# A change to a kernel

A Trainium2 kernel in Tile for eight cores. Each change is traced through the code before it is run; then its result is given, and at the end why.

## The inputs

From the reference program:

~~~python
D_MODEL = 1024
BATCH = 1
SEQ = 256
DEPTH = 1
MOBA_HEADS = 8
MOBA_HEAD_DIM = 64
MOBA_WIDTH = MOBA_HEADS * MOBA_HEAD_DIM
MOBA_BLOCK = 256
MOBA_TOPK = 3
MOBA_Q_CHUNK = 16
ROPE_THETA = 10000.0
GLA_HEADS = 4
GLA_DK = D_MODEL // 4
GLA_DV = D_MODEL // 2
GLA_HEAD_K = GLA_DK // GLA_HEADS
GLA_HEAD_V = GLA_DV // GLA_HEADS
GLA_GATE_RANK = 16
GLA_GATE_NORM = 16.0
GLA_CHUNK = 64
N_BRANCH = 2
RMS_EPS = 1e-6
NEG_INF = -1e30
IN_SPLITS = (
    MOBA_WIDTH, MOBA_WIDTH, MOBA_WIDTH, MOBA_WIDTH,
    GLA_DK, GLA_DK, GLA_DV, GLA_DV,
    GLA_GATE_RANK,
    D_MODEL, D_MODEL,
)
N_IN = sum(IN_SPLITS)
kernel_name = "hybrid_moba_gla_gated_merge"
_drawn_inputs = setup_float32
def setup_float32(seed: int = 0) -> dict:
    key = jax.random.key(0)
    ks = jax.random.split(key, 11)
    nrm = jax.random.normal
    return {
        "x": nrm(ks[0], (BATCH, SEQ, D_MODEL), jnp.float32),
        "norm_in_g": 1.0 + 0.01 * nrm(ks[1], (DEPTH, D_MODEL), jnp.float32),
        "w_in": nrm(ks[2], (DEPTH, D_MODEL, N_IN), jnp.float32) * D_MODEL ** -0.5,
        "b_merge": 0.01 * nrm(ks[3], (DEPTH, N_BRANCH, D_MODEL), jnp.float32),
        "w_gla_fg2": nrm(ks[4], (DEPTH, GLA_GATE_RANK, GLA_DK), jnp.float32) * GLA_GATE_RANK ** -0.5,
        "b_gla_fg": 0.1 * nrm(ks[5], (DEPTH, GLA_DK), jnp.float32),
        "gla_norm_g": 1.0 + 0.01 * nrm(ks[6], (DEPTH, GLA_HEAD_V), jnp.float32),
        "w_proj_a": nrm(ks[7], (DEPTH, MOBA_WIDTH, D_MODEL), jnp.float32) * MOBA_WIDTH ** -0.5,
        "w_proj_b": nrm(ks[8], (DEPTH, GLA_DV, D_MODEL), jnp.float32) * GLA_DV ** -0.5,
        "w_out": nrm(ks[9], (DEPTH, D_MODEL, D_MODEL), jnp.float32) * D_MODEL ** -0.5,
        "norm_f_g": 1.0 + 0.01 * nrm(ks[10], (D_MODEL,), jnp.float32),
    }
def setup_float32(seed=0):
    import zlib
    import numpy as np
    out = dict(_drawn_inputs(seed))
    spreads = {}
    factors = {'norm_in_g': 8.0,
     'b_merge': 43.487,
     'b_gla_fg': 4.095,
     'gla_norm_g': 60.027,
     'norm_f_g': 34.052}
    for name, (base, spread) in spreads.items():
        noise = np.random.default_rng([zlib.crc32(name.encode()), seed]).standard_normal(out[name].shape)
        drawn = base * np.exp(spread * noise) if base else spread * noise
        out[name] = __import__('jax').numpy.asarray(drawn.astype(out[name].dtype))
    for name, factor in factors.items():
        out[name] = (out[name] * factor).astype(out[name].dtype)
    return out
def setup_inputs():
    return {k: jnp.asarray(v).astype(jnp.bfloat16) for k, v in setup_float32(0).items()}
~~~

## The kernel

This version passes the check below.

~~~python
import ml_dtypes
import numpy as np
import concourse.bass as bass
from concourse import mybir
F32 = mybir.dt.float32
BF = mybir.dt.bfloat16
U16 = mybir.dt.uint16
ACT = mybir.ActivationFunctionType
ALU = mybir.AluOpType
AX = mybir.AxisListType
GROUPS = [list(range(8))]
COLS8 = ("core_a", "core_b", "hbm")
HEAD4 = ("core_a", "core_b")
EMAX = 2.0**115
def input_shard_spec():
    return {
        "w_proj_a": (None, None, COLS8),
        "w_proj_b": (None, None, COLS8),
        "w_out": (None, None, COLS8),
        "b_merge": (None, None, COLS8),
        "w_gla_fg2": (None, None, HEAD4),
        "b_gla_fg": (None, HEAD4),
        "gla_norm_g": (None, "hbm"),
        "norm_f_g": (COLS8,),
    }
def _rope_tables():
    half = 32
    inv = 1.0 / (10000.0 ** (np.arange(half, dtype=np.float64) / half))
    ang = np.arange(256, dtype=np.float64)[None, :] * inv[:, None]
    cos, sin = np.cos(ang), np.sin(ang)
    c = np.concatenate([cos, cos], 0)
    s = np.concatenate([sin, -sin], 0)
    tab = np.stack([np.concatenate([c * 0.125, c], 0), np.concatenate([s * 0.125, s], 0)], 1)
    return tab.astype(ml_dtypes.bfloat16)
def kernel(tc, ins, outs):
    nc = tc.nc
    x, out = ins["x"][0], outs[0][0]
    rope = nc.inline_tensor(_rope_tables(), name="rope_tab")
    W = ins["w_in"][0].rearrange("(p k) n -> p k n", k=8)
    V, A, G, PE, SP = nc.vector, nc.scalar, nc.gpsimd, nc.tensor, nc.sync
    mm = PE.matmul
    with (
        tc.sbuf_pool(name="sb", bufs=1) as sb,
        tc.psum_pool(name="ps", bufs=8) as pp,
        tc.manual_schedule(),
    ):
        def ps(shape, dt=F32):
            return pp.tile(shape, dt, tag="ps", name="pst")
        def T(shape, dt, name):
            return sb.tile(shape, dt, name=name)
        OAB = [T([128, 8, 256], BF, f"OAB{j}") for j in range(2)]
        M = T([128, 8, 256], BF, "M")
        F = [T([128, 8, 256], BF, f"F{h}") for h in range(2)]
        SQ = T([128, 8, 2], F32, "SQ")
        xt = [T([128, 1024], BF, f"xt{i}") for i in range(2)]
        g_in = T([128, 8], BF, "g_in")
        w_gf = T([128, 8, 32], BF, "w_gf")
        w_gqk = T([128, 8, 128], BF, "w_gqk")
        w_mqk = T([128, 8, 128], BF, "w_mqk")
        w_gv = T([128, 8, 128], BF, "w_gv")
        w_mv = T([128, 8, 64], BF, "w_mv")
        w_gate = T([128, 8, 128], BF, "w_gate")
        w_ga = T([128, 8, 128], BF, "w_ga")
        w_gb = T([128, 8, 128], BF, "w_gb")
        rt = T([128, 2, 256], BF, "rt")
        cst = T([128, 2, 384], BF, "cst")
        wpab = T([128, 8, 128], BF, "wpab")
        wo = T([128, 8, 128], BF, "wo")
        xres = T([128, 2, 128], BF, "xres")
        wfg = T([128, 64], BF, "wfg")
        bfg = T([128, 64], BF, "bfg")
        gng = T([128, 1], BF, "gng")
        bm = T([128, 2], BF, "bm")
        gf = T([128, 128], BF, "gf")
        V.memset(wfg[:], 0.0)
        V.memset(w_gf[:, :, 16:32], 0.0)
        SP.dma_start(out=xt[0][:], in_=x[0:128, :])
        A.dma_start(out=g_in[:], in_=ins["norm_in_g"][0].rearrange("(p k) -> p k", k=8))
        A.dma_start(out=xt[1][:], in_=x[128:256, :])
        A.dma_start(out=bfg[:], in_=ins["b_gla_fg"][0].partition_broadcast(128))
        A.preload_act_table_set("natural_log_exp_and_others")
        pid = SP.partition_id()
        par = pid % 2
        head = pid // 2
        SP.dma_start(out=w_gf[:, :, 0:16], in_=W[:, :, 3584:3600])
        def wload(tile, specs):
            at = 0
            for off, n in specs:
                SP.dma_start(out=tile[:, :, at : at + n], in_=W[:, :, bass.ds(off, n)])
                at += n
        wload(w_gqk, [(head * 64 + 2048, 64), (head * 64 + 2304, 64)])
        wload(w_mqk, [(pid * 64, 64), (pid * 64 + 512, 64)])
        wload(w_gate, [(pid * 64 + 1536, 64), (pid * 64 + 3072, 64)])
        SP.dma_start(out=rt[:], in_=rope[:, :, :])
        wload(w_gv, [(pid * 64 + 2560, 64), (head * 128 + 64 - par * 64 + 2560, 64)])
        wload(w_mv, [(pid * 64 + 1024, 64)])
        SP.dma_start(out=gng[64:128, :], in_=ins["gla_norm_g"][0].rearrange("(p o) -> p o", o=1))
        SP.dma_start(out=bm[:], in_=ins["b_merge"][0].rearrange("b p -> p b"))
        wload(w_gb, [(pid * 128 + 4624, 128)])
        wload(w_ga, [(pid * 128 + 3600, 128)])
        SP.dma_start(out=gf[:], in_=ins["norm_f_g"][:].partition_broadcast(128))
        SP.dma_start(out=wpab[0:64], in_=ins["w_proj_a"][0].rearrange("(k p) n -> p k n", p=64))
        SP.dma_start(out=wpab[64:128], in_=ins["w_proj_b"][0].rearrange("(k p) n -> p k n", p=64))
        SP.dma_start(out=xres[:], in_=x.rearrange("(a p) d -> p a d", p=128)[:, :, bass.ds(pid * 128, 128)])
        w_out = ins["w_out"][0].rearrange("(k p) n -> p k n", p=128)
        ones = T([128, 128], BF, "ones")
        ident = T([128, 128], BF, "ident")
        onesf = T([128, 128], F32, "onesf")
        perm = T([128, 128], BF, "perm")
        tri = T([128, 128], BF, "tri")
        zero = T([128, 512], BF, "zero")
        V.memset(zero[:], 0.0)
        G.memset(ones[:], 1.0)
        G.affine_select(out=ident[:], in_=ones[:], pattern=[[-1, 128]], compare_op=ALU.is_equal, fill=0.0, base=0, channel_multiplier=1)
        for g in range(4):
            G.dma_start(out=wfg[32 * g : 32 * g + 16, :], in_=ins["w_gla_fg2"][0])
        V.memset(onesf[:], 1.0)
        epsb = T([128, 1], F32, "epsb")
        V.memset(epsb[:], 1e-6)
        eps64 = T([128, 1], F32, "eps64")
        V.memset(eps64[:], 64e-6)
        qb_ = T([64, 256], BF, "qb_")
        kb_ = T([64, 256], BF, "kb_")
        V.memset(qb_[:], 0.0)
        V.memset(kb_[:], 0.0)
        Ab = [T([128, 128], BF, f"Ab{t}") for t in range(3)]
        for t in (0, 2):
            V.memset(Ab[t][:], 0.0)
        vm = [T([128, 64], BF, f"vm{i}") for i in range(2)]
        def warm(n, w=512):
            t = ps([128, w])
            for _ in range(n):
                mm(t[:], zero[:, 0:128], zero[:, 0:w], start=True, stop=True, skip_group_check=True)
        warm(5)
        pv = perm[:].rearrange("p (b h i) -> p b h i", b=2, h=2)
        iv = ident[:].rearrange("p (b h i) -> p b h i", b=2, h=2)
        G.tensor_copy(pv[:, :, 0, :], iv[:, :, 1, :])
        G.tensor_copy(pv[:, :, 1, :], iv[:, :, 0, :])
        G.affine_select(out=tri[:], in_=zero[:, 0:128], pattern=[[-1, 128]], compare_op=ALU.is_ge, fill=-1e30, base=0, channel_multiplier=1)
        with tc.collective(replica_groups=GROUPS, shared_outs=[OAB[0][0:64], OAB[1][64:128], M[:], F[0][0:64], F[1][64:128], SQ[:]], sems=6) as cc:
            s1, s2, s3, s4, s5, s6 = cc.sems
            sel = G.affine_select
            cq, ck = cst[:, 0], cst[:, 1]
            mid = T([128, 128], BF, "mid")
            upto = cq[:, 256:384]
            past = ck[:, 256:384]
            def blk(ap, side, w):
                return ap.rearrange("p (n h w) -> p n h w", h=2, w=w)[:, :, side, :]
            def tri3(ap, w):
                return ap.rearrange("p (n w) -> p n w", w=w)
            sel(out=upto, in_=ones[:], pattern=[[1, 128]], compare_op=ALU.is_ge, fill=0.0, base=0, channel_multiplier=-1)
            sel(out=tri3(mid[:], 32), in_=tri3(ones[:], 32), pattern=[[32, 4], [0, 32]], compare_op=ALU.is_ge, fill=0.0, base=15, channel_multiplier=-1)
            G.tensor_tensor(cq[:, 0:128], upto, mid[:], ALU.subtract)
            G.tensor_tensor(ck[:, 0:128], mid[:], upto, ALU.subtract)
            sel(out=past, in_=ones[:], pattern=[[-1, 128]], compare_op=ALU.is_ge, fill=0.0, base=-1, channel_multiplier=1)
            for w, at in ((64, 128), (32, 192)):
                n = 64 // w
                sel(out=tri3(cq[:, at : at + 64], w), in_=blk(upto, 1, w), pattern=[[-2 * w, n], [0, w]], compare_op=ALU.is_ge, fill=0.0, base=-w, channel_multiplier=1)
                sel(out=tri3(ck[:, at : at + 64], w), in_=blk(past, 0, w), pattern=[[2 * w, n], [0, w]], compare_op=ALU.is_ge, fill=0.0, base=w - 1, channel_multiplier=-1)
            hT = T([128, 8, 256], BF, "hT")
            G8 = T([128, 8, 128], BF, "G8")
            ssq = T([128, 2], F32, "ssq")
            rstd = T([128, 2], F32, "rstd")
            lnx = T([128, 2], F32, "lnx")
            junk = T([128, 1024], BF, "junk")
            R = T([128, 256], F32, "R")
            dg = T([128, 2, 128], F32, "dg")
            rb = ps([128, 256])
            gfp = ps([128, 256])
            V.tensor_copy(G8[:], g_in[:].unsqueeze(2).to_broadcast([128, 8, 128]))
            for i in range(2):
                xv = xt[i][:].rearrange("t (p k) -> t k p", k=8)
                for h in range(2):
                    tp = ps([128, 4, 128], BF)
                    ks = slice(4 * h, 4 * h + 4)
                    for k in range(4):
                        PE.transpose(tp[:, k, :], xv[:, 4 * h + k, :], ident[:])
                    V.tensor_tensor(hT[:, ks, 128 * i : 128 * i + 128], tp[:], G8[:, ks], ALU.mult)
            A.activation(junk[:], xt[0][:], ACT.Square, accum_out=ssq[:, 0:1])
            A.activation(junk[:], xt[1][:], ACT.Square, accum_out=ssq[:, 1:2])
            A.activation(lnx[:], ssq[:], ACT.Ln, bias=epsb[:], scale=1.0 / 1024)
            A.activation(rstd[:], lnx[:], ACT.Exp, scale=-0.5)
            for i in range(2):
                A.mul(dg[:, i, :], ident[:], rstd[:, i : i + 1])
            gfT = T([128, 256], BF, "gfT")
            for i in range(2):
                tk = slice(128 * i, 128 * i + 128)
                for k in range(2):
                    for g in range(4):
                        mm(gfp[32 * g : 32 * g + 32, tk], w_gf[:, 2 * g + k, :], hT[:, 2 * g + k, tk], start=(k == 0), stop=(k == 1), tile_position=(0, 32 * g), skip_group_check=True)
            V.tensor_copy(gfT[:], gfp[:])
            def projT(w, n, between=None, at=4):
                t = ps([n, 256])
                for k in range(8):
                    if between and k == at:
                        between()
                    mm(t[:], w[:, k, :], hT[:, k, :], start=(k == 0), stop=(k == 7))
                return t
            def projN1(w, n, i, t=None):
                t = t or ps([128, n])
                for k in range(8):
                    mm(t[:], hT[:, k, 128 * i : 128 * i + 128], w[:, k, :], start=(k == 0), stop=(k == 7))
                return t
            gngf = T([128, 1], F32, "gngf")
            bmf = T([128, 2], F32, "bmf")
            zp = [ps([128, 64]) for _ in range(2)]
            def zmm():
                for i in range(2):
                    mm(zp[i][:], gfT[:, 128 * i : 128 * i + 128], wfg[:], start=True, stop=True)
                for i in range(2):
                    mm(rb[:, 128 * i : 128 * i + 128], onesf[:], dg[:, i, :], start=True, stop=True)
            gqkp = projT(w_gqk, 128, zmm)
            z = T([128, 2, 64], F32, "z")
            za = T([128, 2, 64], F32, "za")
            L = T([128, 2, 64], BF, "L")
            for i in range(2):
                V.scalar_tensor_tensor(z[:, i], zp[i][:], rstd[:, i : i + 1], bfg[:], ALU.mult, ALU.add)
            A.activation(za[:], z[:], ACT.Abs)
            V.tensor_copy(R[:], rb[:])
            V.tensor_scalar(z[:], z[:], 0.0, None, ALU.min)
            A.activation(za[:], za[:], ACT.Exp, scale=-1.0)
            A.activation(za[:], za[:], ACT.Ln, bias=1.0)
            gqk = T([128, 256], BF, "gqk")
            V.tensor_tensor(L[:], z[:], za[:], ALU.subtract)
            V.tensor_tensor(gqk[:], gqkp[:], R[:], ALU.mult)
            mqkp = projT(w_mqk, 128)
            mqk = T([128, 256], BF, "mqk")
            V.tensor_tensor(mqk[:], mqkp[:], R[:], ALU.mult)
            t12 = T([128, 2, 256], BF, "t12")
            El = T([128, 256], BF, "El")
            Ev = T([128, 384], BF, "Ev")
            Dl = ps([128, 256])
            Dv = ps([128, 384])
            sides = [slice(0, 64), slice(64, 128)]
            for i in range(2):
                for a, pr in enumerate(sides):
                    mm(Dl[pr, 128 * i : 128 * i + 128], L[:, i], cst[:, a, 0:128], start=True, stop=True)
            A.activation(El[:], Dl[:], ACT.Exp, scale=1.0 / 16)
            for i in range(2):
                for a, pr in enumerate(sides):
                    o = Dv[pr, 0:256].rearrange("p (l t w) -> p t l w", l=2, t=2)[:, i]
                    mm(o, L[:, i], cst[:, a, 128:256], start=True, stop=True)
            for a, pr in enumerate(sides):
                mm(Dv[pr, 256:384], L[:, 1 - a], cst[:, a, 256:384], start=True, stop=True)
            A.activation(Ev[:], Dv[:], ACT.Exp, scale=1.0 / 16)
            V.tensor_tensor(t12[:], mqk[:].unsqueeze(1).to_broadcast([128, 2, 256]), rt[:], ALU.mult)
            qkp = ps([128, 256])
            qkr = [T([64, 256], BF, f"qkr{s}") for s in range(2)]
            gtp = projT(w_gate, 128)
            mm(qkp[:], ident[:], t12[:, 0, :], start=True, stop=False)
            mm(qkp[:], perm[:], t12[:, 1, :], start=False, stop=True)
            Sp = [ps([128, 128 + 128 * i]) for i in range(2)]
            for i in range(2):
                mm(Sp[i][:, 128 * i : 128 * i + 128], ident[:], tri[:], start=True, stop=False, skip_group_check=True)
            gvp = [projN1(w_gv, 128, 0)]
            zg = T([128, 256], F32, "zg")
            eg = T([128, 256], F32, "eg")
            Gt = T([128, 256], F32, "Gt")
            for a in range(2):
                A.copy(qkr[a][:], qkp[sides[a], :])
            qr, kr = qkr
            ql = T([64, 256], BF, "ql")
            kl = T([64, 256], BF, "kl")
            qa_ = T([64, 128], BF, "qa_")
            ka_ = T([64, 128], BF, "ka_")
            qc_ = T([64, 128], BF, "qc_")
            kc_ = T([64, 128], BF, "kc_")
            def v4(ap, w, side):
                return ap.rearrange("p (n h w) -> p n h w", h=2, w=w)[:, :, side, :]
            def v3(ap, w):
                return ap.rearrange("p (n w) -> p n w", w=w)
            V.tensor_scalar(El[:], El[:], EMAX, 1.0 / EMAX, ALU.min, ALU.max)
            V.tensor_tensor(ql[:], El[0:64, :], gqk[0:64, :], ALU.mult)
            V.tensor_tensor(kl[:], El[64:128, :], gqk[64:128, :], ALU.mult)
            V.tensor_tensor(v4(qb_[:], 64, 1), v3(Ev[0:64, 0:128], 64), v4(gqk[0:64, :], 64, 1), ALU.mult)
            V.tensor_tensor(v4(kb_[:], 64, 0), v3(Ev[64:128, 0:128], 64), v4(gqk[64:128, :], 64, 0), ALU.mult)
            V.tensor_tensor(zg[:], gtp[:], R[:], ALU.mult)
            A.activation(eg[:], zg[:], ACT.Exp, scale=-1.0)
            V.tensor_tensor(v3(qc_[:], 32), v3(Ev[0:64, 128:256], 32), v4(gqk[0:64, :], 32, 1), ALU.mult)
            V.tensor_tensor(v3(kc_[:], 32), v3(Ev[64:128, 128:256], 32), v4(gqk[64:128, :], 32, 0), ALU.mult)
            G.tensor_tensor(qa_[:], Ev[0:64, 256:384], gqk[0:64, 128:256], ALU.mult)
            G.tensor_tensor(ka_[:], Ev[64:128, 256:384], gqk[64:128, 0:128], ALU.mult)
            G.tensor_copy(gngf[64:128, :], gng[64:128, :])
            G.tensor_copy(bmf[:], bm[:])
            for i in range(2):
                for j in range(i + 1):
                    mm(Sp[i][:, 128 * j : 128 * j + 128], qr[:, 128 * i : 128 * i + 128], kr[:, 128 * j : 128 * j + 128], start=False, stop=(j == i), skip_group_check=True)
            Ap = ps([128, 2, 128])
            Ao = ps([128, 128])
            mm(Ao[:], ka_[:], qa_[:], start=True, stop=True)
            mm(Ap[:, 0, :], kb_[:, 0:128], qb_[:, 0:128], start=True, stop=False, skip_group_check=True)
            mm(Ap[:, 1, :], kb_[:, 128:256], qb_[:, 128:256], start=False, stop=False, skip_group_check=True)
            for t in range(2):
                for j in range(2):
                    c = 32 * (2 * t + j)
                    mm(Ap[64 * j : 64 * j + 32, t, 64 * j + 32 : 64 * j + 64], kc_[:, c : c + 32], qc_[:, c : c + 32], start=False, stop=False, skip_group_check=True)
                for j in range(4):
                    c = 32 * (4 * t + j)
                    mm(Ap[32 * j : 32 * j + 32, t, 32 * j : 32 * j + 32], kl[:, c : c + 32], ql[:, c : c + 32], start=False, stop=(t == 1 and j == 3), skip_group_check=True)
            nmx = [T([128, 1], F32, f"nmx{i}") for i in range(2)]
            lsum = [T([128, 1], F32, f"lsum{i}") for i in range(2)]
            rl = [T([128, 1], F32, f"rl{i}") for i in range(2)]
            Pb = [T([128, 128 + 128 * i], BF, f"Pb{i}") for i in range(2)]
            def pexp(i):
                A.activation(Pb[i][:], Sp[i][:], ACT.Exp, bias=nmx[i][:], accum_out=lsum[i][:])
            gvp.append(projN1(w_gv, 128, 1))
            vg = [T([128, 128], BF, f"vg{i}") for i in range(2)]
            def gvout(i):
                V.tensor_scalar(vg[i][:], gvp[i][:], rstd[:, i : i + 1], None, ALU.mult)
            gvout(0)
            V.tensor_scalar(eg[:], eg[:], 2.0**60, None, ALU.min)
            for i in range(2):
                V.tensor_reduce(nmx[i][:], Sp[i][:], AX.X, ALU.max, negate=True)
            A.copy(Ab[1][:], Ao[:])
            A.activation(eg[:], eg[:], ACT.Ln, bias=1.0)
            for t in (0, 2):
                V.copy_predicated(Ab[t][:], upto.bitcast(U16), Ap[:, t // 2, :])
            pexp(0)
            A.activation(eg[:], eg[:], ACT.Exp, scale=-1.0)
            pexp(1)
            gvout(1)
            G.tensor_tensor(Gt[:], zg[:], eg[:], ALU.mult)
            obp = [ps([128, 128]) for _ in range(2)]
            sq = [T([128, 128], BF, f"sq{i}") for i in range(2)]
            mm(obp[0][:], vg[0][:], Ab[0][:], start=True, stop=True)
            mm(obp[1][:], vg[0][:], Ab[1][:], start=True, stop=False)
            mm(obp[1][:], vg[1][:], Ab[2][:], start=False, stop=True)
            for i in range(2):
                A.activation(sq[i][:], obp[i][:], ACT.Square)
            def pnorm(j):
                V.reciprocal(rl[j][:], lsum[j][:])
                V.tensor_scalar(Pb[j][:], Pb[j][:], rl[j][:], None, ALU.mult)
            pnorm(0)
            pnorm(1)
            zz = [T([128, 256], F32, f"zz{j}") for j in range(2)]
            def sig(j):
                V.tensor_tensor(zz[j][:], gp[j][:], R[:], ALU.mult)
                A.activation(zz[j][:], zz[j][:], ACT.Sigmoid, bias=bmf[:, j : j + 1])
            PT = T([128, 384], BF, "PT")
            lno = [T([128, 128], F32, f"lno{i}") for i in range(2)]
            ro = [T([128, 128], F32, f"ro{i}") for i in range(2)]
            obg = [T([128, 128], F32, f"obg{i}") for i in range(2)]
            oa = T([64, 256], BF, "oa")
            ob = T([128, 256], BF, "ob")
            hi = sides[1]
            mvp = [ps([128, 64]) for _ in range(2)]
            ssp = [ps([128, 128]) for _ in range(2)]
            gp = [None, ps([128, 256])]
            PTp = ps([128, 384], BF)
            oap = ps([64, 256])
            def gb(k0, k1):
                for k in range(k0, k1):
                    mm(gp[1][:], w_gb[:, k, :], hT[:, k, :], start=(k == 0), stop=(k == 7))
            def vmout(i):
                A.mul(vm[i][:], mvp[i][:], rstd[:, i : i + 1])
            projN1(w_mv, 64, 0, mvp[0])
            vmout(0)
            for i in range(2):
                gb(i, i + 1)
                mm(ssp[i][:], ones[:], sq[i][:], start=True, stop=True)
                A.activation(lno[i][hi], ssp[i][hi], ACT.Ln, bias=eps64[hi], scale=1.0 / 128)
            for j in range(3):
                PE.transpose(PTp[:, 128 * j : 128 * j + 128], (Pb[0][:] if j == 0 else Pb[1][:, 128 * j - 128 : 128 * j]), ident[:])
            projN1(w_mv, 64, 1, mvp[1])
            gb(2, 8)
            for i in range(2):
                A.activation(ro[i][hi], lno[i][hi], ACT.Exp, scale=-0.5)
                V.scalar_tensor_tensor(obg[i][hi], obp[i][0:64, :], gngf[hi], Gt[hi, 128 * i : 128 * i + 128], ALU.mult, ALU.mult)
            vmout(1)
            V.tensor_copy(PT[:], PTp[:])
            for i in range(2):
                V.tensor_tensor(ob[hi, 128 * i : 128 * i + 128], obg[i][hi], ro[i][hi], ALU.mult)
            mm(oap[:], vm[0][:], PT[:, 0:256], start=True, stop=False, skip_group_check=True)
            mm(oap[:, 128:256], vm[1][:], PT[:, 256:384], start=False, stop=True, skip_group_check=True)
            V.tensor_tensor(oa[:], oap[:], Gt[0:64, :], ALU.mult)
            gp[0] = projT(w_ga, 128)
            A.preload_act_table_set("sigmoid_and_others")
            mg = T([128, 256], BF, "mg")
            fin = T([128, 256], BF, "fin")
            sqf = T([128, 2], F32, "sqf")
            inc2 = cc.remote_dma_broadcast_einops(OAB[1][64:128], ob[64:128, :], remote_sem=s2, repeat="R p t -> S p R t")
            inc1 = cc.remote_dma_broadcast_einops(OAB[0][0:64], oa[:], remote_sem=s1, repeat="R p t -> S p R t")
            V.memset(wo[:, 0, 0:1], 0.0)
            SP.dma_start(out=wo[:], in_=w_out)
            sig(1)
            sig(0)
            A.preload_act_table_set("natural_log_exp_and_others")
            ym = [[T([128, 128], BF, f"ym{j}{i}") for i in range(2)] for j in range(2)]
            for j in (1, 0):
                pr = sides[j]
                cc.wait_inc((s1, s2)[j], (inc1, inc2)[j], acquire=[OAB[j][pr]])
                for i in range(2):
                    tk = slice(128 * i, 128 * i + 128)
                    yp = ps([128, 128])
                    for r in range(8):
                        mm(yp[:], wpab[pr, r, :], OAB[j][pr, r, tk], start=(r == 0), stop=(r == 7))
                    V.tensor_tensor(ym[j][i][:], yp[:], zz[j][:, tk], ALU.mult)
            for i in range(2):
                V.tensor_tensor(mg[:, 128 * i : 128 * i + 128], ym[0][i][:], ym[1][i][:], ALU.add)
            inc3 = cc.remote_dma_broadcast_einops(M[:], mg[:], remote_sem=s3, repeat="R p t -> S p R t")
            cc.wait_inc(s3, inc3, acquire=[M[:]])
            warm(7)
            op = [ps([128, 128]) for _ in range(2)]
            for i in range(2):
                mm(op[i][:], ident[:], xres[:, i], start=True, stop=False)
            for i in range(2):
                for r in range(8):
                    mm(op[i][:], M[:, r, 128 * i : 128 * i + 128], wo[:, r, :], start=False, stop=(r == 7))
                A.activation(junk[:, 0:128], op[i][:], ACT.Square, accum_out=sqf[:, i : i + 1])
                V.tensor_tensor(fin[:, 128 * i : 128 * i + 128], op[i][:], gf[:], ALU.mult)
            inc5 = cc.remote_dma_broadcast_einops(SQ[:], sqf[:], remote_sem=s5, repeat="R p t -> S p R t")
            inc4 = [
                cc.remote_dma_broadcast_einops(F[h][sides[h]], fin[sides[h]], remote_sem=(s4, s6)[h], repeat="R p t -> S p R t")
                for h in range(2)
            ]
            cc.wait_inc(s5, inc5, acquire=[SQ[:]])
            tot = T([128, 2], F32, "tot")
            lnf = T([128, 2], F32, "lnf")
            rf = T([128, 2], F32, "rf")
            V.tensor_reduce(tot[:], SQ[:].rearrange("p r i -> p i r"), AX.X, ALU.add)
            A.activation(lnf[:], tot[:], ACT.Ln, bias=epsb[:], scale=1.0 / 1024)
            A.activation(rf[:], lnf[:], ACT.Exp, scale=-0.5)
            for h, pr in enumerate(sides):
                cc.wait_inc((s4, s6)[h], inc4[h], acquire=[F[h][pr]])
                yo = [T([128, 1024], BF, f"yo{h}{i}") for i in range(2)]
                for i, r0, eng in ((1, 4, A), (0, 0, V), (0, 4, V), (1, 0, V)):
                    src = F[h][pr, r0 : r0 + 4, 128 * i : 128 * i + 128]
                    dst = yo[i][pr, 128 * r0 : 128 * r0 + 512].rearrange("p (r d) -> p r d", r=4)
                    if eng is V:
                        V.tensor_scalar(dst, src, rf[pr, i : i + 1], None, ALU.mult)
                    else:
                        A.mul(dst, src, rf[pr, i : i + 1])
                    if eng is V and (i, r0) != (0, 0):
                        t0 = 128 * i + 64 * h
                        (G if i else SP).dma_start(out=out[t0 : t0 + 64, :], in_=yo[i][pr, :])
~~~

## The check

Each version is built for the chip and then run in the instruction-level simulator with its race detector on. The run must end, and the outputs must be finite and agree with the reference within bounds. A version can fail by a data race, a semaphore race, a deadlock, NaN or inf, wrong values, a read of memory that it has not written, or a refusal by the build. The simulator fills memory that was never written with NaN and refuses most reads of bytes that still belong to an earlier tile. Tile gives a tile its slot at its first write; tiles of one tag take their slots in the order in which the code first writes them, while other ready work may be reordered; a deadlock over slots is found when the kernel is built. The race detector takes semaphore waits and drains, with what follows from them, as order. Queue order serves between TensorE's matmuls and transposes, except in the row-tile case below; on another engine it does not order a compute instruction's write after an earlier compute instruction's read, whatever the distance. It also counts as data races, when nothing orders them, two engines on one PSUM bank and 32-partition quadrant, reads included; two matmuls from different row tiles of one tiling mode into one bank and quadrant; and two Pool instructions in which different Q7 cores both read or both write the same 16 partitions, the cores being counted from each operand's start partition. A wait on an engine's compute instruction covers its earlier compute instructions. Most reads of SBUF or PSUM bytes last written under another tensor's name are refused, padding included.

## Change 1, to the kernel above

~~~diff
--- before.py
+++ after.py
@@ -30,8 +30,7 @@
     cos, sin = np.cos(ang), np.sin(ang)
     c = np.concatenate([cos, cos], 0)
     s = np.concatenate([sin, -sin], 0)
-    tab = np.stack([np.concatenate([c * 0.125, c], 0), np.concatenate([s * 0.125, s], 0)], 1)
-    return tab.astype(ml_dtypes.bfloat16)
+    return np.stack([c, s], 1).astype(ml_dtypes.bfloat16)
 def kernel(tc, ins, outs):
     nc = tc.nc
     x, out = ins["x"][0], outs[0][0]
@@ -90,8 +89,8 @@
                 at += n
         wload(w_gqk, [(head * 64 + 2048, 64), (head * 64 + 2304, 64)])
         wload(w_mqk, [(pid * 64, 64), (pid * 64 + 512, 64)])
+        SP.dma_start(out=rt[0:64], in_=rope[:, :, :])
         wload(w_gate, [(pid * 64 + 1536, 64), (pid * 64 + 3072, 64)])
-        SP.dma_start(out=rt[:], in_=rope[:, :, :])
         wload(w_gv, [(pid * 64 + 2560, 64), (head * 128 + 64 - par * 64 + 2560, 64)])
         wload(w_mv, [(pid * 64 + 1024, 64)])
         SP.dma_start(out=gng[64:128, :], in_=ins["gla_norm_g"][0].rearrange("(p o) -> p o", o=1))
@@ -204,25 +203,31 @@
             gngf = T([128, 1], F32, "gngf")
             bmf = T([128, 2], F32, "bmf")
             zp = [ps([128, 64]) for _ in range(2)]
-            def zmm():
-                for i in range(2):
-                    mm(zp[i][:], gfT[:, 128 * i : 128 * i + 128], wfg[:], start=True, stop=True)
-                for i in range(2):
-                    mm(rb[:, 128 * i : 128 * i + 128], onesf[:], dg[:, i, :], start=True, stop=True)
-            gqkp = projT(w_gqk, 128, zmm)
+            gqkp = ps([128, 256])
+            def gqkmm(k0, k1):
+                for k in range(k0, k1):
+                    mm(gqkp[:], w_gqk[:, k, :], hT[:, k, :], start=(k == 0), stop=(k == 7))
+            gqkmm(0, 2)
+            for i in range(2):
+                mm(zp[i][:], gfT[:, 128 * i : 128 * i + 128], wfg[:], start=True, stop=True)
+            gqkmm(2, 5)
+            for i in range(2):
+                mm(rb[:, 128 * i : 128 * i + 128], onesf[:], dg[:, i, :], start=True, stop=True)
+            gqkmm(5, 8)
             z = T([128, 2, 64], F32, "z")
             za = T([128, 2, 64], F32, "za")
             L = T([128, 2, 64], BF, "L")
             for i in range(2):
                 V.scalar_tensor_tensor(z[:, i], zp[i][:], rstd[:, i : i + 1], bfg[:], ALU.mult, ALU.add)
-            A.activation(za[:], z[:], ACT.Abs)
+            V.tensor_scalar(za[:], z[:], -80.0, None, ALU.max)
+            A.activation(za[:], za[:], ACT.Exp, scale=-1.0)
             V.tensor_copy(R[:], rb[:])
-            V.tensor_scalar(z[:], z[:], 0.0, None, ALU.min)
-            A.activation(za[:], za[:], ACT.Exp, scale=-1.0)
+            V.tensor_scalar(z[:], z[:], 80.0, 0.0, ALU.add, ALU.min)
             A.activation(za[:], za[:], ACT.Ln, bias=1.0)
+            A.copy(rt[64:128], rt[0:64])
             gqk = T([128, 256], BF, "gqk")
+            V.tensor_tensor(gqk[:], gqkp[:], R[:], ALU.mult)
             V.tensor_tensor(L[:], z[:], za[:], ALU.subtract)
-            V.tensor_tensor(gqk[:], gqkp[:], R[:], ALU.mult)
             mqkp = projT(w_mqk, 128)
             mqk = T([128, 256], BF, "mqk")
             V.tensor_tensor(mqk[:], mqkp[:], R[:], ALU.mult)
@@ -256,8 +261,8 @@
             zg = T([128, 256], F32, "zg")
             eg = T([128, 256], F32, "eg")
             Gt = T([128, 256], F32, "Gt")
-            for a in range(2):
-                A.copy(qkr[a][:], qkp[sides[a], :])
+            A.mul(qkr[0][:], qkp[sides[0], :], 0.125)
+            A.copy(qkr[1][:], qkp[sides[1], :])
             qr, kr = qkr
             ql = T([64, 256], BF, "ql")
             kl = T([64, 256], BF, "kl")
@@ -270,14 +275,14 @@
             def v3(ap, w):
                 return ap.rearrange("p (n w) -> p n w", w=w)
             V.tensor_scalar(El[:], El[:], EMAX, 1.0 / EMAX, ALU.min, ALU.max)
+            V.tensor_tensor(v4(qb_[:], 64, 1), v3(Ev[0:64, 0:128], 64), v4(gqk[0:64, :], 64, 1), ALU.mult)
+            V.tensor_tensor(v4(kb_[:], 64, 0), v3(Ev[64:128, 0:128], 64), v4(gqk[64:128, :], 64, 0), ALU.mult)
             V.tensor_tensor(ql[:], El[0:64, :], gqk[0:64, :], ALU.mult)
             V.tensor_tensor(kl[:], El[64:128, :], gqk[64:128, :], ALU.mult)
-            V.tensor_tensor(v4(qb_[:], 64, 1), v3(Ev[0:64, 0:128], 64), v4(gqk[0:64, :], 64, 1), ALU.mult)
-            V.tensor_tensor(v4(kb_[:], 64, 0), v3(Ev[64:128, 0:128], 64), v4(gqk[64:128, :], 64, 0), ALU.mult)
+            V.tensor_tensor(v3(qc_[:], 32), v3(Ev[0:64, 128:256], 32), v4(gqk[0:64, :], 32, 1), ALU.mult)
+            V.tensor_tensor(v3(kc_[:], 32), v3(Ev[64:128, 128:256], 32), v4(gqk[64:128, :], 32, 0), ALU.mult)
             V.tensor_tensor(zg[:], gtp[:], R[:], ALU.mult)
             A.activation(eg[:], zg[:], ACT.Exp, scale=-1.0)
-            V.tensor_tensor(v3(qc_[:], 32), v3(Ev[0:64, 128:256], 32), v4(gqk[0:64, :], 32, 1), ALU.mult)
-            V.tensor_tensor(v3(kc_[:], 32), v3(Ev[64:128, 128:256], 32), v4(gqk[64:128, :], 32, 0), ALU.mult)
             G.tensor_tensor(qa_[:], Ev[0:64, 256:384], gqk[0:64, 128:256], ALU.mult)
             G.tensor_tensor(ka_[:], Ev[64:128, 256:384], gqk[64:128, 0:128], ALU.mult)
             G.tensor_copy(gngf[64:128, :], gng[64:128, :])
@@ -325,8 +330,8 @@
             mm(obp[0][:], vg[0][:], Ab[0][:], start=True, stop=True)
             mm(obp[1][:], vg[0][:], Ab[1][:], start=True, stop=False)
             mm(obp[1][:], vg[1][:], Ab[2][:], start=False, stop=True)
-            for i in range(2):
-                A.activation(sq[i][:], obp[i][:], ACT.Square)
+            V.tensor_tensor(sq[0][:], obp[0][:], obp[0][:], ALU.mult)
+            A.activation(sq[1][:], obp[1][:], ACT.Square)
             def pnorm(j):
                 V.reciprocal(rl[j][:], lsum[j][:])
                 V.tensor_scalar(Pb[j][:], Pb[j][:], rl[j][:], None, ALU.mult)
@@ -362,7 +367,7 @@
             for j in range(3):
                 PE.transpose(PTp[:, 128 * j : 128 * j + 128], (Pb[0][:] if j == 0 else Pb[1][:, 128 * j - 128 : 128 * j]), ident[:])
             projN1(w_mv, 64, 1, mvp[1])
-            gb(2, 8)
+            gb(2, 6)
             for i in range(2):
                 A.activation(ro[i][hi], lno[i][hi], ACT.Exp, scale=-0.5)
                 V.scalar_tensor_tensor(obg[i][hi], obp[i][0:64, :], gngf[hi], Gt[hi, 128 * i : 128 * i + 128], ALU.mult, ALU.mult)
@@ -372,6 +377,7 @@
                 V.tensor_tensor(ob[hi, 128 * i : 128 * i + 128], obg[i][hi], ro[i][hi], ALU.mult)
             mm(oap[:], vm[0][:], PT[:, 0:256], start=True, stop=False, skip_group_check=True)
             mm(oap[:, 128:256], vm[1][:], PT[:, 256:384], start=False, stop=True, skip_group_check=True)
+            gb(6, 8)
             V.tensor_tensor(oa[:], oap[:], Gt[0:64, :], ALU.mult)
             gp[0] = projT(w_ga, 128)
             A.preload_act_table_set("sigmoid_and_others")
@@ -432,4 +438,4 @@
                         A.mul(dst, src, rf[pr, i : i + 1])
                     if eng is V and (i, r0) != (0, 0):
                         t0 = 128 * i + 64 * h
-                        (G if i else SP).dma_start(out=out[t0 : t0 + 64, :], in_=yo[i][pr, :])
+                        (SP if i else G).dma_start(out=out[t0 : t0 + 64, :], in_=yo[i][pr, :])
~~~

### Trace

1. Hunks in order.
- `_rope_tables`: the table shrinks from [128, 2, 256] to [64, 2, 256] and the 0.125 factor goes.
- `rt[0:64]` is loaded from `rope` ahead of `w_gate`; rows 64 to 127 are no longer loaded.
- `zmm` inside `projT` becomes `gqkmm(0, 2)`, the two `zp` matmuls, `gqkmm(2, 5)`, the two `rb` matmuls, `gqkmm(5, 8)` (PSUM tag `ps`).
- Log-sigmoid: `Abs` goes and a clamp at -80 takes its place. `A.copy(rt[64:128], rt[0:64])` is added, and `gqk` moves before `L`.
- `qkr[0]` comes from `A.mul(..., 0.125)`.
- The VectorE products for `qb_`, `kb_`, `ql`, `kl`, `qc_`, `kc_` are reordered.
- `sq[0]` comes from a VectorE product with `obp[0]` given twice; `sq[1]` stays an ACT Square.
- `gb(2, 8)` becomes `gb(2, 6)` and, after `oap`, `gb(6, 8)`.
- The issuing queues of the last stores are swapped.

2. Rope table. `c` and `s` are [64, 256], and `np.stack([c, s], 1)` is [64, 2, 256], the shape of `rt[0:64]`. The old rows 64 to 127 were unscaled `c`, `s`; the copy fills them with the same values. Rows 0 to 63 lose 0.125. Who writes `rt[64:128]` before `t12` reads all 128 rows? `A.copy(rt[64:128], rt[0:64])` stands earlier in the code, so Tile carries DMA to copy to `t12`. ScalarE has SBUF read and write ports, and 64 partitions from 64 is a legal start. Closed.

3. Scale. `qkp[0:64]` is t12[:, 0] plus the permuted t12[:, 1]. The permutation swaps 32-halves inside each 64-row block, so rows 0 to 63 hold only q. `A.mul(qkr[0][:], qkp[sides[0], :], 0.125)` restores the factor, a power of two and so exact apart from subnormals. K stays unscaled, as before.

4. PSUM slots around `gqkp`. Earlier first writes ran `gqkp` (k=0), then `zp[0]`, `zp[1]`, `rb` at k=4. Now they run `gqkp` (k=0, 1), `zp[0]`, `zp[1]`, `rb` after k=4. The order is identical, so these tiles take their slots in the same order. First matmul k=0 has start, middle k=4 neither flag, last k=7 stop. Does an interleaved start clear `gqkp`'s bits? Each `ps` tile has its own 2 KiB bank, and a start clears only its own bank. Its readers `R` and `gqk` come after `gqkmm(5, 8)` in the code. No slot cycle is introduced.

5. Log-sigmoid arithmetic. For z = -5: za = -5, exp(5) = 148.4, ln(149.4) = 5.007; z becomes min(75, 0) = 0; L = -5.007, correct. For z = -100: za = -80, softplus = 80, z becomes -20, L = -100, correct. For z = 20: exp(-20), ln near 2e-9, L near 0, correct. Does exp overflow? exp(80) = 5.5e34 is below 3.4e38. The Ln input can thus reach about 2^115 at the clamp. The `eg` path caps its Ln input at 2.0**60, a hint that very large Ln inputs are delicate; the Trainium skill does not give a range. With z of spread about 8, only rare entries pass 2^60. This is a minor doubt, with no NaN shown.

6. Hazards there. `V.tensor_scalar(z[:], z[:], 80.0, 0.0, ALU.add, ALU.min)` overwrites `z` after the VectorE instruction that read it into `za`; both operands are Tile-tracked tiles, so the dependency is recorded. `L` waits on the ACT Ln. `gqk` needs only `gqkp` and `R`, both written above.

7. Reordered VectorE products. `qb_`, `kb_` and the others each read `El`, `Ev`, `gqk` and write disjoint tiles. `ql` and `kl` still follow the El clamp. `El[64:128]` with `gqk[64:128]` start in one quadrant. Nothing is consumed earlier than it is made.

8. `V.tensor_tensor(sq[0][:], obp[0][:], obp[0][:], ALU.mult)`. Is each operand legal? `obp` is `[ps([128, 128]) for _ in range(2)]`, hence PSUM; both tensor inputs are `obp[0]`. The Trainium skill's page "PSUM — Partial Sum Buffer" allows a VectorE instruction at most one tensor input from PSUM; with two, trn2 reads the second as zeros without raising an error. Its exemptions are pointer scalars and two MATCH pairs, and `tensor_tensor` is neither. Naming the same address twice is not listed as an exemption.

9. Consequence if it runs. `sq[0]` is all 0, so `ssp[0]` is 0. `lno[0]` = ln(64e-6) and `ro[0]` = exp(-0.5 * that) = 125 in every row and token of the first half, instead of 1/sqrt(mean square + 64e-6). `ob[64:128, 0:128]` then loses its normalisation on every core and goes through `wpab` into the merge and the output. That would be finite but wrong for tokens 0 to 127. If the operand rule is enforced when the instruction is built, the kernel is refused before any value exists. Its form, a count of PSUM tensor inputs with named exemptions, is one that can be tested from the operands alone. No printed line routes `obp[0]` through SBUF first.

10. Bank conflict at `obp`. VectorE reads `obp[0]`, ACT reads `obp[1]`; these are separate tiles and so separate banks. No conflict arises.

11. `gb` split. `gp[1]` is first written at `gb(0, 1)`, unchanged. The k=2..5 matmuls, then `oap`, then k=6, 7 with stop at 7. `oap` has its own bank, and its start leaves `gp[1]`'s bits alone. First-write order `mvp[0]`, `gp[1]`, `ssp[0]`, `ssp[1]`, `PTp`, `mvp[1]`, `oap`, `gp[0]` is unchanged. `sig(1)` reads `gp[1]` after k=7.

12. Final stores. For i=0 the store follows the two V halves of `yo[0]`; for i=1 it follows V's (1, 0), with A's (1, 4) tracked by tile. G and SP both may store SBUF to DRAM, and the `t0` ranges 0, 64, 128, 192 are disjoint. Harmless.

13. Weighing. The only certain fault is step 8, an operand pair VectorE may not take; it holds on every schedule. It would be met at the build if operands are checked there, otherwise as wrong values through step 9. The Ln range in step 5 ranks far below. The forecast is a build refusal, with wrong values as the near alternative.

Verdict before the run: the build refuses it (chance of passing: 10 in 100).

### Result

The version was refused by the build.

~~~text
AssertionError: tensor_tensor: in0 and in1 cannot both be in PSUM; an instruction reads at most one non-scalar input from PSUM (copy one to SBUF first)
~~~

## Trying a fix

Step 8 found it: the message's `in0` and `in1` are both `obp[0][:]`, a tile of the PSUM pool, in the change's `sq[0]` line. One PSUM read into SBUF must precede the product; this keeps the square on VectorE. No other printed VectorE instruction has two PSUM tensor inputs.

~~~diff
--- before.py
+++ after.py
@@ -331,5 +331,7 @@
             mm(obp[1][:], vg[0][:], Ab[1][:], start=True, stop=False)
             mm(obp[1][:], vg[1][:], Ab[2][:], start=False, stop=True)
-            V.tensor_tensor(sq[0][:], obp[0][:], obp[0][:], ALU.mult)
+            obc = T([128, 128], F32, "obc")
+            V.tensor_copy(obc[:], obp[0][:])
+            V.tensor_tensor(sq[0][:], obc[:], obc[:], ALU.mult)
             A.activation(sq[1][:], obp[1][:], ACT.Square)
             def pnorm(j):
~~~

The copy has one PSUM input and the product has two SBUF inputs starting at partition 0, so the operand rule holds. `obc` is float32, so only `sq[0]` rounds, and it adds 512 bytes per partition. PSUM first writes keep their order. The remaining doubt is a fault hidden by the refusal, chiefly the Ln of `za`, whose input may reach about 2^115 at the clamp; entries that negative should be rare, so a pass is likely. Chance of passing: 83 in 100.

The patched version passed the check.

The run confirms that the refusal is gone and, in the simulator alone and not on a chip, that no second fault hid behind it. The patch cures the fault: one PSUM input for the copy, none for the product. It keeps the square of the first half on VectorE, as the change wanted, and costs one added VectorE instruction and the SBUF tile `obc`. The doubt over the Ln of `za` brought no failure.

## Why change 1 failed

The Trainium skill's page "PSUM — Partial Sum Buffer" sets the deciding rule: a VectorE instruction takes at most one tensor input from PSUM. The build's message shows that one tile named twice still makes two inputs. The operands alone show it, so no schedule matters. Before the change, `A.activation(sq[i][:], obp[i][:], ACT.Square)` took a single PSUM tensor, and that form protected these lines.

On a chip. The build refuses this version, so no program exists and nothing reaches a chip.

The trace in hindsight. The forecast was right. Step 8 decided it: both inputs traced to the PSUM pool, the one-input rule applied, the exemptions gone through, the repeated tile not accepted as an excuse. Step 9 described values for a program that was never made; it was conditional, so not false.

Two details are false. Step 4 counts `R` among the readers of `gqkp`, while `V.tensor_copy(R[:], rb[:])` reads `rb`; only the product into `gqk` reads `gqkp`. Step 7 says that the reordered products each read `El`, `Ev` and `gqk`, while `ql` and `kl` read `El` with `gqk` and the other four read `Ev` with `gqk`. The 125 in step 9 recounts: 64e-6 to the power -0.5 is 1/0.008.

Step 5 left a doubt about large Ln inputs. The patched version keeps the clamp at -80 and passed, so for the test's inputs the doubt is closed in the simulator. Its passing agrees there with the conclusions of steps 2, 4, 7, 11 and 12, though no run tested those hunks alone.

To carry over. When an elementwise step is moved from ScalarE to VectorE, trace each tensor input of the new instruction to its pool: two from PSUM are refused, even when both are the same tile, as in squaring by `tensor_tensor`.
